# Finer-grained start of the first projection: weight panel 0 in six pieces, x loads re-interleaved, warm-up matmuls on constant operands, first contraction chunks issued by hand

A Trainium2 kernel in Tile, reviewed for correctness before it was run.

## The reference

~~~python
import math
import jax, jax.numpy as jnp
from jax import lax
import numpy as np
D_MODEL = 1024
BATCH = 1
SEQ = 512
DEPTH = 1
CHUNK = 64
Q_BLOCK = 128
N_MEM = 256
MIX_WIDTH = D_MODEL
FOX_WIDTH = MIX_WIDTH // 2
HGRN_WIDTH = MIX_WIDTH - FOX_WIDTH
FOX_HEAD_DIM = 64
FOX_HEADS = FOX_WIDTH // FOX_HEAD_DIM
HGRN_KEY_DIM = 128
HGRN_HEADS = HGRN_WIDTH // HGRN_KEY_DIM
HGRN_VAL_DIM = HGRN_WIDTH // HGRN_HEADS
X_HEADS = 4
X_HEAD_DIM = D_MODEL // X_HEADS
D_FF = 4 * D_MODEL
EPS = 1e-6
SPLITS = (FOX_WIDTH, FOX_WIDTH, FOX_WIDTH, FOX_HEADS, HGRN_WIDTH, HGRN_WIDTH, HGRN_WIDTH, HGRN_WIDTH)
IN_COLS = sum(SPLITS)
kernel_name = "hymba_fox_hgrn2_memory_block"
def rmsnorm(x, g):
    xf = x.astype(jnp.float32)
    y = xf * lax.rsqrt(jnp.mean(xf * xf, axis=-1, keepdims=True) + EPS)
    return (y * g.astype(jnp.float32)).astype(x.dtype)
def fox_attention(q, k, v, log_f):
    b_, h_, s_, d_ = q.shape
    nb = s_ // Q_BLOCK
    scale = 1.0 / math.sqrt(d_)
    F = jnp.cumsum(log_f, axis=-1)
    qb = q.reshape(b_, h_, nb, Q_BLOCK, d_).transpose(2, 0, 1, 3, 4)
    Fb = F.reshape(b_, h_, nb, Q_BLOCK).transpose(2, 0, 1, 3)
    pos = jnp.arange(s_, dtype=jnp.int32).reshape(nb, Q_BLOCK)
    key_pos = jnp.arange(s_, dtype=jnp.int32)
    def block(args):
        qi, Fi, pi = args
        s = jnp.einsum('bhqd,bhkd->bhqk', qi, k).astype(jnp.float32) * scale
        s = s + Fi[..., None] - F[:, :, None, :]
        mask = pi[:, None] >= key_pos[None, :]
        s = jnp.where(mask, s, -jnp.inf)
        p = jax.nn.softmax(s, axis=-1)
        return jnp.einsum('bhqk,bhkd->bhqd', p.astype(v.dtype), v)
    out = lax.map(block, (qb, Fb, pos))
    return out.transpose(1, 2, 0, 3, 4).reshape(b_, h_, s_, d_)
def hgrn2_chunkwise(q, f_logit, i, lb):
    b_, s_, _ = q.shape
    n_c = s_ // CHUNK
    def heads(t, d):
        return t.astype(jnp.float32).reshape(b_, n_c, CHUNK, HGRN_HEADS, d).transpose(1, 0, 3, 2, 4)
    lbh = lb.astype(jnp.float32).reshape(HGRN_HEADS, 1, HGRN_KEY_DIM)
    f = lbh + (1.0 - lbh) * jax.nn.sigmoid(heads(f_logit, HGRN_KEY_DIM))
    kk = 1.0 - f
    g = jnp.log(f)
    qq = jax.nn.silu(heads(q, HGRN_KEY_DIM))
    ii = heads(i, HGRN_VAL_DIM)
    causal = jnp.tril(jnp.ones((CHUNK, CHUNK), dtype=bool))
    def step(state, inp):
        qc, kc, ic, gc = inp
        bcum = jnp.cumsum(gc, axis=2)
        diff = bcum[:, :, :, None, :] - bcum[:, :, None, :, :]
        decay = jnp.exp(jnp.where(causal[:, :, None], diff, -jnp.inf))
        attn = jnp.einsum('bhtd,bhsd,bhtsd->bhts', qc, kc, decay)
        intra = jnp.einsum('bhts,bhsv->bhtv', attn, ic)
        inter = jnp.einsum('bhtd,bhdv->bhtv', qc * jnp.exp(bcum), state)
        b_last = bcum[:, :, -1]
        k_dec = kc * jnp.exp(b_last[:, :, None, :] - bcum)
        new_state = jnp.exp(b_last)[..., None] * state + jnp.einsum('bhsd,bhsv->bhdv', k_dec, ic)
        return new_state, intra + inter
    s0 = jnp.zeros((b_, HGRN_HEADS, HGRN_KEY_DIM, HGRN_VAL_DIM), jnp.float32)
    _, outs = lax.scan(step, s0, (qq, kk, ii, g))
    return outs.transpose(1, 0, 3, 2, 4).reshape(b_, s_, HGRN_HEADS, HGRN_VAL_DIM)
def memory_cross_attention(h, mem_n, w_q, w_kv, w_o):
    b_, s_, _ = h.shape
    m_ = mem_n.shape[1]
    q = (h @ w_q).reshape(b_, s_, X_HEADS, X_HEAD_DIM)
    kv = mem_n @ w_kv
    k, v = jnp.split(kv, 2, axis=-1)
    k = k.reshape(b_, m_, X_HEADS, X_HEAD_DIM)
    v = v.reshape(b_, m_, X_HEADS, X_HEAD_DIM)
    s = jnp.einsum('bshd,bmhd->bhsm', q, k).astype(jnp.float32) / math.sqrt(X_HEAD_DIM)
    p = jax.nn.softmax(s, axis=-1)
    o = jnp.einsum('bhsm,bmhd->bshd', p.astype(v.dtype), v).reshape(b_, s_, D_MODEL)
    return o @ w_o
def setup_inputs(seed: int = 0) -> dict:
    key = jax.random.key(seed)
    ks = jax.random.split(key, 20)
    nrm = lambda k, shape, s: jax.random.normal(k, shape, jnp.float32) * s
    gain = lambda k, shape: 1.0 + 0.02 * jax.random.normal(k, shape, jnp.float32)
    return {
        "x": nrm(ks[0], (BATCH, SEQ, D_MODEL), 1.0),
        "mem": nrm(ks[1], (BATCH, N_MEM, D_MODEL), 1.0),
        "norm_mix_g": gain(ks[2], (DEPTH, D_MODEL)),
        "w_in": nrm(ks[3], (DEPTH, D_MODEL, IN_COLS), D_MODEL ** -0.5),
        "fox_f_bias": 1.0 + 0.1 * jax.random.normal(ks[4], (DEPTH, FOX_HEADS), jnp.float32),
        "hgrn_lb_logits": nrm(ks[5], (DEPTH + 1, HGRN_WIDTH), 0.1),
        "hgrn_norm_g": gain(ks[6], (DEPTH, HGRN_VAL_DIM)),
        "w_out": nrm(ks[7], (DEPTH, MIX_WIDTH, D_MODEL), MIX_WIDTH ** -0.5),
        "norm_x_g": gain(ks[8], (DEPTH, D_MODEL)),
        "norm_mem_g": gain(ks[9], (DEPTH, D_MODEL)),
        "w_xq": nrm(ks[10], (DEPTH, D_MODEL, D_MODEL), D_MODEL ** -0.5),
        "w_xkv": nrm(ks[11], (DEPTH, D_MODEL, 2 * D_MODEL), D_MODEL ** -0.5),
        "w_xo": nrm(ks[12], (DEPTH, D_MODEL, D_MODEL), D_MODEL ** -0.5),
        "norm_ff_g": gain(ks[13], (DEPTH, D_MODEL)),
        "w1": nrm(ks[14], (DEPTH, D_MODEL, D_FF), D_MODEL ** -0.5),
        "w2": nrm(ks[15], (DEPTH, D_FF, D_MODEL), D_FF ** -0.5),
        "final_norm_g": gain(ks[16], (D_MODEL,)),
    }
def reference(x, mem, norm_mix_g, w_in, fox_f_bias, hgrn_lb_logits, hgrn_norm_g, w_out,
              norm_x_g, norm_mem_g, w_xq, w_xkv, w_xo, norm_ff_g, w1, w2, final_norm_g):
    b_, s_, _ = x.shape
    lbs = jnp.cumsum(jax.nn.softmax(hgrn_lb_logits.astype(jnp.float32), axis=0), axis=0)
    split_idx = list(np.cumsum(SPLITS)[:-1])
    h = x
    for l in range(DEPTH):
        hn = rmsnorm(h, norm_mix_g[l])
        proj = hn @ w_in[l]
        fq, fk, fv, ff, gq, gf, gi, gg = jnp.split(proj, split_idx, axis=-1)
        to_heads = lambda t: t.reshape(b_, s_, FOX_HEADS, FOX_HEAD_DIM).transpose(0, 2, 1, 3)
        log_f = jax.nn.log_sigmoid((ff + fox_f_bias[l]).astype(jnp.float32)).transpose(0, 2, 1)
        fox_out = fox_attention(to_heads(fq), to_heads(fk), to_heads(fv), log_f)
        fox_out = fox_out.transpose(0, 2, 1, 3).reshape(b_, s_, FOX_WIDTH)
        rec = hgrn2_chunkwise(gq, gf, gi, lbs[l])
        rec = rmsnorm(rec, hgrn_norm_g[l]) * jax.nn.silu(
            gg.astype(jnp.float32).reshape(b_, s_, HGRN_HEADS, HGRN_VAL_DIM))
        rec = rec.reshape(b_, s_, HGRN_WIDTH).astype(h.dtype)
        h = h + jnp.concatenate([fox_out, rec], axis=-1) @ w_out[l]
        mem_n = rmsnorm(mem, norm_mem_g[l])
        h = h + memory_cross_attention(rmsnorm(h, norm_x_g[l]), mem_n, w_xq[l], w_xkv[l], w_xo[l])
        u = rmsnorm(h, norm_ff_g[l]) @ w1[l]
        h = h + jnp.square(jax.nn.relu(u)) @ w2[l]
    return rmsnorm(h, final_norm_g)
_drawn_inputs = setup_inputs
def setup_inputs(seed=0):
    import zlib
    import numpy as np
    out = dict(_drawn_inputs(seed))
    spreads = {}
    factors = {'norm_mix_g': 3.644,
     'fox_f_bias': 2.781,
     'hgrn_lb_logits': 8.0,
     'hgrn_norm_g': 6.769,
     'norm_x_g': 8.0,
     'norm_mem_g': 8.0,
     'norm_ff_g': 11.574,
     'final_norm_g': 8.212}
    for name, (base, spread) in spreads.items():
        noise = np.random.default_rng([zlib.crc32(name.encode()), seed]).standard_normal(out[name].shape)
        drawn = base * np.exp(spread * noise) if base else spread * noise
        out[name] = __import__('jax').numpy.asarray(drawn.astype(out[name].dtype))
    for name, factor in factors.items():
        out[name] = (out[name] * factor).astype(out[name].dtype)
    return out
~~~

## The kernel before

This version passed the check below.

Parts that the change does not touch are left out, as marked.

~~~python
from collections import deque
from contextlib import ExitStack, nullcontext
import concourse.bass as bass
import concourse.tile as tile
from concourse import mybir
from concourse._compat import with_exitstack
from concourse.masks import make_identity
F32 = mybir.dt.float32
R = mybir.dt.float32r
U8 = mybir.dt.uint8
AF = mybir.ActivationFunctionType
ALU = mybir.AluOpType
AX = mybir.AxisListType
P = 128
S = 512
NT = S // P
D = 1024
KC = D // P
M = 256
WT = 256
FH = 8
FD = 64
DFF = 4096
HG = 512
EPS = 1e-6
H1, H2, B0 = 1.0, 1.6, 3.0
GF = 5
WARM, WARM2 = 7, 4
P1, P2, P3, P4, PW, PE7 = 20, 20, 20, 10, -20, 40
MT, NF = 2, 1
F1, F2, F3, F4, B1 = 1.6, 3.2, 1.5, 1.0, 2.0
FX = (4.4, 4.4, 5.4, 5.4), (3.3, 3.9, 4.5, 5.1)
X1, X2, X3, X4 = 1.5, 2.0, 1.5, 2.0
NEG = -3.0e38
SEVEN = (1, 2, 3, 4, 5, 6, 7)
RAWS, HB, LOADS = 5, 4, 8
COPIES = {12: 2, 19: 1, 20: 0, 24: 1}
PACE = (164.0, 4.7), (301.0, 11.5)
@with_exitstack
def emit(
    ctx: ExitStack,
    tc: tile.TileContext,
    x: bass.AP,
    mem: bass.AP,
    norm_mix_g: bass.AP,
    w_in: bass.AP,
# ... lines 47 to 60 left out
):
    nc = tc.nc
    te, ve, ac, gp = nc.tensor, nc.vector, nc.scalar, nc.gpsimd
    x, mem, w_in, w_out = x[0], mem[0], w_in[0], w_out[0]
    w_xq, w_xkv, w_xo, w1, w2 = w_xq[0], w_xkv[0], w_xo[0], w1[0], w2[0]
    out = out[0]
    cp = ctx.enter_context(tc.tile_pool(name="cp", bufs=1))
    wrp = ctx.enter_context(tc.tile_pool(name="wrp", bufs=2))
    whp = ctx.enter_context(tc.tile_pool(name="whp", bufs=4))
    wlp = ctx.enter_context(tc.tile_pool(name="wlp", bufs=4))
    ap_ = ctx.enter_context(tc.tile_pool(name="ap", bufs=4))
    s4p = ctx.enter_context(tc.tile_pool(name="s4p", bufs=12))
    k4p = ctx.enter_context(tc.tile_pool(name="k4p", bufs=4))
    q2p = ctx.enter_context(tc.tile_pool(name="q2p", bufs=4))
    t4p = ctx.enter_context(tc.tile_pool(name="t4p", bufs=1))
    t2p = ctx.enter_context(tc.tile_pool(name="t2p", bufs=10))
    s3p = ctx.enter_context(tc.tile_pool(name="s3p", bufs=3))
    smp = ctx.enter_context(tc.tile_pool(name="smp", bufs=16))
    drp = ctx.enter_context(tc.tile_pool(name="drp", bufs=1, space=bass.MemoryType.DRAM))
    mmp = ctx.enter_context(tc.tile_pool(name="mmp", bufs=3, space=bass.MemoryType.PSUM))
    pvp = ctx.enter_context(tc.tile_pool(name="pvp", bufs=1, space=bass.MemoryType.PSUM))
    scp = ctx.enter_context(tc.tile_pool(name="scp", bufs=2, space=bass.MemoryType.PSUM))
    trp = ctx.enter_context(tc.tile_pool(name="trp", bufs=2, space=bass.MemoryType.PSUM))
    def act_tile(name):
        return ap_.tile([P, KC, S], R, tag="act", name=name)
    def s4(shape, name, dt=F32):
        return s4p.tile([P] + shape, dt, tag="s4", name=name)
    def k4(shape, name, dt=F32):
        return k4p.tile([P] + shape, dt, tag="k4", name=name)
    def q2(name):
        return q2p.tile([P, S], R, tag="q2", name=name)
    def t4(name):
        return t4p.tile([P, D], F32, tag="t4", name=name)
    def t2(name, dt=F32, shape=(S,)):
        return t2p.tile([P] + list(shape), dt, tag="t2", name=name)
    def sm(n, name):
        if n > 8:
            return s3p.tile([P, n], F32, tag="s3", name=name, padded_shape=[P, 32])
        return smp.tile([P, n], F32, tag="sm", name=name, padded_shape=[P, 8])
    def mm(name, shape=(S,)):
        return mmp.tile([P] + list(shape), F32, tag="mm", name=name)
    def pvt(name):
        return pvp.tile([P, S], F32, tag="pv", name=name)
    def sc(name, shape=(S,)):
        return scp.tile([P] + list(shape), F32, tag="sc", name=name)
    def tr(name, shape=(S,)):
        return trp.tile([P] + list(shape), F32, tag="tr", name=name)
# ... lines 108 to 111 left out
    def wide(w, *n0s):
# ... lines 113 to 116 left out
        ]
    specs = []
    for n0 in (2056, 2312, 1544, 1800, 1024):
        specs.append(panel(w_in, n0))
    GORDER = ("1", "5", "6", "3", "7", "2", "4")
    def block0(rc):
        r, c = int(rc[0]), int(rc[1])
        return w_in[r * S : (r + 1) * S, 2568 + c * S : 2568 + (c + 1) * S].rearrange("(k p) n -> p k n", p=P)
    specs += [lambda name=name: product_unit(name) for name in GORDER]
    specs[4].append((slice(WT, WT + FH), w_in[:, 1536:1544].rearrange("(k p) n -> p k n", p=P)))
    def pair(p):
        return [
            (slice(0, P), w_in[:, p * P : (p + 1) * P].rearrange("(k p) n -> p k n", p=P)),
            (slice(P, 2 * P), w_in[:, 512 + p * P : 512 + (p + 1) * P].rearrange("(k p) n -> p k n", p=P)),
        ]
    specs += [pair(0), pair(1), panel(w_in, 1024 + WT), pair(2), *wide(w_xkv, D), pair(3), *wide(w_xkv, D + S)]
    LATE = len(specs)
    for j in range(4):
        specs.append(panel(w_xkv, j * WT))
    for j in range(4):
        specs.append(panel(w_out, j * WT))
    for j in range(2):
        specs.append(panel(w_xq, j * WT))
    QORDER = [(1, name) for name in "1562743"]
    QFIRST = len(specs)
    specs += [lambda g=g, n=n: q_unit(g, n) for g, n in QORDER]
    for j in range(4):
        specs.append(panel(w_xo, j * WT))
    NG = DFF // HG
    stream = []
    state = {"used": 0, "halves": 0}
    copies, copied = deque(), set()
    UW, UK = WT + FH, KC // 2
    def new_parts(shape, name):
        pad = [P, UK * (UW + FH)]
        hi = whp.tile([P, shape[0] * shape[1]], R, tag="wh", name=f"wh{name}", padded_shape=pad)
        lo = wlp.tile([P, shape[0] * shape[1]], R, tag="wl", name=f"wl{name}", padded_shape=pad)
        return [t.rearrange("p (k n) -> p k n", k=shape[0]) for t in (hi, lo)]
    order_only = mybir.DependencyInfo(mybir.DependencyClass.NoSync, mybir.DependencyReason.DATA)
    at_split, pinned = {}, {}
    def behind(at, first, why):
        tc.add_manual_dep(at.ins, first.ins.name, order_only, reason=why)
# ... lines 159 to 181 left out
    def load_unit(name, spec, ks, parts=1, between=None):
        nw = max(sl.stop for sl, _ in spec)
        uk = ks.stop - ks.start
        hi, lo = new_parts([uk, nw], name)
        state["halves"] += 1
        if len(stream) >= LATE and state["halves"] % 3 == 0:
            raw_ = t4(f"wr{name}")
        else:
            raw_ = wrp.tile([P, uk * nw], F32, tag="wr", name=f"wr{name}", padded_shape=[P, UK * UW])
        raw_ = raw_.rearrange("p (k n) -> p k n", k=uk)
        nk = uk // parts
        splits = []
        for q in range(parts):
            qs, src_ks = slice(q * nk, (q + 1) * nk), slice(ks.start + q * nk, ks.start + (q + 1) * nk)
            for sl, src in spec:
                dma = nc.sync.dma_start(raw_[:, qs, sl], src[:, src_ks, :])
                if len(stream) == 4:
                    tc.keep_in_program_order(dma)
            if between is not None:
                between(q)
            for _ in range(next((n for at, n in reversed(COPIES.items()) if len(stream) >= at), 0)):
                if copies:
                    tc.keep_in_program_order(copies.popleft()())
            splits.append(split_of(hi[:, qs, :], lo[:, qs, :], raw_[:, qs, :], name))
        return (hi, lo), splits
    def load_next(parts=2, between=None):
        i = len(stream)
        if i >= len(specs):
            return []
        if callable(specs[i]):
            return specs[i]()
        units, splits = [], []
        uk = specs[i][0][1].shape[1] // 2
        for n in range(2):
            note = None if between is None else (lambda q, n=n: between(n * parts // 2 + q))
            unit, some = load_unit(f"{i}{'ab'[n]}", specs[i], slice(n * uk, (n + 1) * uk), parts // 2, note)
            units.append(unit)
            splits += some
        stream.append(tuple([u[x] for u in units] for x in range(2)))
        return splits
    raw0, sums7 = {}, []
    def load_block(name, rc, tiles):
        raw0[name] = tiles
        for u, t in enumerate(tiles):
            tc.keep_in_program_order(nc.sync.dma_start(t, block0(rc)[:, 2 * u : 2 * u + 2, :]))
    def early_sum():
        load_block("5", "00", [s4p.tile([P, 2, S], F32, tag="s4", name=f"wrs5{u}") for u in "ab"])
        for u in range(2):
            tc.keep_in_program_order(gp.dma_start(raw0["5"][u], block0("01")[:, 2 * u : 2 * u + 2, :], accum_op=ALU.add))
    def second_sum():
        t = t4("wrs6b").rearrange("p (k n) -> p k n", k=2)
        load_block("6", "11", [s4p.tile([P, 2, S], F32, tag="s4", name="wrs6a"), t])
        for u in range(2):
            tc.keep_in_program_order(gp.dma_start(raw0["6"][u], raw0["5"][u], accum_op=ALU.add, max_dma_last_dim=2048))
# ... lines 236 to 241 left out
    def product_unit(name):
        names = [f"{len(stream)}{u}" for u in "ab"]
        parts = [new_parts([2, S], n) for n in names]
        stream.append(tuple([u[x] for u in parts] for x in range(2)))
        if name in "13":
            pad = [P, UK * UW]
            tiles = [wrp.tile([P, 2 * S], F32, tag="wr", name=f"wr0{name}{u}", padded_shape=pad) for u in "ab"]
            load_block(name, "00" if name == "1" else "11", [t.rearrange("p (k n) -> p k n", k=2) for t in tiles])
        if name == "1":
            for k in range(4):
                t = q2p.tile([P, S], F32, tag="q2", name=f"wrs7{k}")
# ... lines 253 to 255 left out
        for u in range(2):
            hi, lo = parts[u]
            if name == "7":
                jobs += [split_of(hi[:, k, :], lo[:, k, :], sums7[2 * u + k]) for k in range(2)]
# ... lines 260 to 264 left out
        if name in "24":
            jobs += [lambda: tc.keep_in_program_order(copies.popleft()())] * 4
        if name == "3":
            jobs.append(lambda: load_block("5", "10", raw0["5"]))
        return jobs
    def parts_of(i):
        return 1 if QFIRST <= i < QFIRST + len(QORDER) else 2
    q_raw = {}
    def q_unit(g, name):
# ... lines 274 to 277 left out
        else:
            if name == "6":
                raw = q_raw[g] = s4([UK, WT], f"wrq{g}{name}")
            else:
# ... lines 282 to 284 left out
                else:
                    raw = wrp.tile([P, D], F32, tag="wr", name=f"wrq{g}{name}", padded_shape=[P, UK * UW])
# ... lines 287 to 293 left out
        if name == "6":
            jobs.append(lambda: tc.keep_in_program_order(gp.dma_start(raw, block_q(g, "10"), accum_op=ALU.add)))
        return jobs
    def next_panel():
        while len(stream) < len(specs) and sum(parts_of(i) for i in range(state["used"], len(stream) + 1)) <= 4:
            for split in load_next():
                with ahead(PW):
                    split()
        r = stream[state["used"]]
        state["used"] += 1
        return r
    def chunk(t, k, sl):
        if isinstance(t, list):
            n = KC // len(t)
            return t[k // n][:, k % n, sl]
        return t[:, k, sl]
    def gemm_fm(ps, wt, col, ahi, alo, n=S, order=range(KC), begun=False, late=False):
        whi, wlo = wt
        sl = slice(col, col + P)
        for n_, k in enumerate(order):
            hi, lo = chunk(ahi, k, slice(0, n)), chunk(alo, k, slice(0, n))
            wh, wl = chunk(whi, k, sl), chunk(wlo, k, sl)
            (wb, lo), (wc, hc) = ((wl, hi), (wh, lo)) if late else ((wh, lo), (wl, hi))
            te.matmul(ps, wh, hi, start=n_ == 0 and not begun, stop=False)
            te.matmul(ps, wb, lo, start=False, stop=False)
            at = te.matmul(ps, wc, hc, start=False, stop=k == order[-1])
            yield presum.tick(3 * n / 2400, at)
    def gemm_tm(ps, wt, ahi, alo, tb, nk=KC):
        whi, wlo = wt
        sl = slice(tb * P, (tb + 1) * P)
        for k in range(nk):
            hi, lo = chunk(ahi, k, sl), chunk(alo, k, sl)
            n = whi[0].shape[2]
            wh, wl = chunk(whi, k, slice(0, n)), chunk(wlo, k, slice(0, n))
            te.matmul(ps, hi, wh, start=k == 0, stop=False)
            te.matmul(ps, hi, wl, start=False, stop=False)
            at = te.matmul(ps, lo, wh, start=False, stop=k == nk - 1)
            yield presum.tick(3 * n / 2400, at)
    def gemm_wide(pss, ahi, alo, done):
        for half in range(2):
            whi, wlo = next_panel()
            for u in range(2):
                for tb, ps in enumerate(pss):
                    sl = slice(tb * P, (tb + 1) * P)
                    for kk in range(2):
                        k = 4 * half + 2 * u + kk
                        hi, lo = chunk(ahi, k, sl), chunk(alo, k, sl)
                        te.matmul(ps, hi, whi[u][:, kk, :], start=k == 0, stop=False)
                        te.matmul(ps, hi, wlo[u][:, kk, :], start=False, stop=False)
                        at = te.matmul(ps, lo, whi[u][:, kk, :], start=False, stop=k == KC - 1)
                        yield presum.tick(3 * S / 2400, at)
                    if k == KC - 1:
                        done(tb, ps)
    def ahead(n):
# ... lines 348 to 370 left out
            self.credit = max(self.credit, 0.0)
    def fill_rest(fl):
        while fl.q:
            yield fl.step()
    fill = Fill()
    def run_now(gen):
        for _ in gen:
            pass
    ctx.enter_context(tc.manual_schedule(engines={mybir.EngineType.PE}))
    ident = cp.tile([P, P], F32, name="ident")
    make_identity(nc, ident)
    xt = ap_.tile([P, NT, D], F32, tag="act", name="xt")
    gmr = t2("gmr", F32, (P,))[0:KC, :]
    ac.dma_start(gmr, norm_mix_g[0].rearrange("(k p) -> k p", p=P))
    def load_x(g, n=WT):
        gs = slice(g, g + n)
        nc.sync.dma_start(xt[:, :, gs], x[:, gs].rearrange("(t p) n -> p t n", p=P))
    def more_x(q):
        if q == 0:
            load_x(P, P)
        if q < 3:
            load_x((q + 1) * WT)
    load_x(0, P)
    zero = t2("zero", mybir.dt.bfloat16)
    ve.memset(zero, 0.0)
    act0 = sm(1, "act0")
    ac.activation(act0, zero[:, 0:1], AF.Identity)
    first = load_next(4, more_x)
    rows = t2("rows", F32, (P,))[0:33, :]
    for r, src in ((0, norm_x_g), (8, norm_mem_g), (16, norm_ff_g)):
        nc.sync.dma_start(rows[r : r + 8, :], src[0].rearrange("(k p) -> k p", p=P))
    nc.sync.dma_start(rows[24:25, :], hgrn_norm_g)
    nc.sync.dma_start(rows[25:33, :], hgrn_lb_logits.rearrange("r (k p) -> (r k) p", p=P))
    warm = pvt("warm")
    for _ in range(WARM):
        te.matmul(warm, zero[:, 0:P], zero, start=True, stop=True)
    mhalf = cp.tile([P, 16], F32, name="mhalf")
    ve.memset(mhalf, -0.5)
    def rstd_of(ms, n, name, r=None, scale=1.0):
        e = sm(n, name + "e")
        gp.tensor_scalar(e, ms, scale, EPS, op0=ALU.mult, op1=ALU.add)
        if r is None:
            r = sm(n, name)
        gp.tensor_tensor(r, e, mhalf[:, 0:n], op=ALU.pow)
        return r
    def norm_rows(t, name):
        ms = sm(2, name + "m")
        for i in range(2):
            junk = t2(f"{name}j{i}")
            ac.activation(junk, t[:, i * S : (i + 1) * S], AF.Square, scale=1.0 / 32.0, accum_out=ms[:, i : i + 1])
        ve.tensor_tensor(ms[:, 0:1], ms[:, 0:1], ms[:, 1:2], ALU.add)
        r = rstd_of(ms[:, 0:1], 1, name + "r")
        ve.tensor_scalar(t, t, r, None, op0=ALU.mult)
    mlev = (1, 2, 4, 8, 16, 32, 64)
    mku = cp.tile([P, 2, 6, 32], U8, name="mku")
# ... lines 426 to 436 left out
    id64 = cp.tile([P, 64], F32, name="id64")
    gp.tensor_tensor(id64, ident[:, 0:64], ident[:, 64:128], op=ALU.add)
    tri = cp.tile([P, 2, P], F32, name="tri")
    gp.memset(tri, 1.0)
    gp.affine_select(out=tri[:, 0, :], in_=tri[:, 0, :], compare_op=ALU.is_ge, fill=0.0, base=0, pattern=[[1, P]], channel_multiplier=-1)
    park = ap_.tile([P, KC, S], F32, tag="act", name="park")
    parked = set()
    hn_hi, hn_lo = act_tile("hn_hi"), act_tile("hn_lo")
    xTd = drp.tile([4, P, 2, S], F32, name="xTd")
    SUMS = {"5": ("00", "01"), "7": ("01", "11"), "6": ("11", "5")}
# ... lines 447 to 459 left out
    def sum_jobs(kind, g):
        block = {"u": block1, "d": block2, "q": block_q}[kind]
        shape = [P, 2, S] if kind == "d" else [P, UK, WT]
        for name in SUMS:
            wsum[kind, g, name] = drp.tile(shape, F32, name=f"ws{kind}{g}{name}")
# ... lines 465 to 468 left out
        def sums():
            for name, (_, b) in SUMS.items():
# ... lines 471 to 474 left out
                yield gp.dma_start(wsum[kind, g, name], src, accum_op=ALU.add, **more)
        return [lambda name=name: first(name) for name in SUMS], sums()
    class Presum:
        def __init__(self):
            self.jobs, self.spent, self.next, self.at = deque(), 0.0, PACE[0][0], None
        def emit(self):
            while self.jobs:
                dma = next(self.jobs[0], None)
                if dma is None:
                    self.jobs.popleft()
                    continue
                sync = mybir.DependencyInfo(mybir.DependencyClass.Sync, mybir.DependencyReason.DATA)
                tc.add_manual_dep(dma.ins, self.at.ins.name, sync, reason="presum")
                if self.spent >= PACE[-1][0]:
# ... lines 489 to 491 left out
                return dma
        def tick(self, us, at):
            self.spent, self.at = self.spent + us, at
            while self.jobs and self.spent >= self.next:
                gap = next(gap for begin, gap in reversed(PACE) if self.next >= begin)
                if gap is None:
                    self.next = min(begin for begin, _ in PACE if begin > self.next)
                    continue
                self.emit()
                self.next += gap
            return us
    presum = Presum()
    sets = [sum_jobs("q", 1)]
    for g in range(DFF // HG):
        if g + 1 in SEVEN:
            sets.append(sum_jobs("u", g + 1))
        sets.append(sum_jobs("d", g))
    copies.extend(sets[0][0])
    for i in range(1, len(sets), 2):
        for some in zip(*(c for c, _ in sets[i : i + 2])):
            copies.extend(some)
    presum.jobs.extend(j for _, j in sets)
    ms0 = sm(NT, "ms0")
    gv = cp.tile([P, 33], F32, name="gv")
    lmx, lden = sm(4, "lmx"), sm(4, "lden")
    le = cp.tile([P, 2, 4], F32, name="le")
    lb, oml = cp.tile([P, 4], F32, name="lb"), cp.tile([P, 4], F32, name="oml")
    xps = {}
    def x_T(c):
        xps[c] = (tr, sc, pvt)[(0, 0, 1, 1, 2, 0, 0, 1)[c]](f"xn{c}")
        for tb in range(NT):
            te.transpose(xps[c][:, tb * P : (tb + 1) * P], xt[:, tb, c * P : (c + 1) * P], ident)
    def x_hi(c):
        ac.activation(hn_hi[:, c, :], xps[c], AF.Identity, scale=g_mix[:, c : c + 1])
    def x_lo(c):
        ve.scalar_tensor_tensor(hn_lo[:, c, :], xps[c], g_mix[:, c : c + 1], f(hn_hi[:, c, :]), op0=ALU.mult, op1=ALU.subtract)
    def x_park(c):
        part, dst = c // 2, park[:, c, :]
        if c % 2 == 0:
            ac.activation(dst, xps[c], AF.Copy)
        else:
            ve.tensor_copy(dst, xps[c])
        parked.add(c)
        if c ^ 1 in parked:
            gp.dma_start(xTd[part], park[:, 2 * part : 2 * part + 2, :])
    def x_sq(tb):
        junk = s4([D], f"x0j{tb}")
        if tb < 2:
            ac.activation(junk, xt[:, tb, :], AF.Square, scale=1.0 / 32.0, accum_out=ms0[:, tb : tb + 1])
        else:
            ve.tensor_tensor_reduce(out=junk, in0=xt[:, tb, :], in1=xt[:, tb, :], scale=1.0 / D, scalar=0.0, op0=ALU.mult, op1=ALU.add, accum_out=ms0[:, tb : tb + 1])
    gmp = pvt("gmp")[:, 0:KC]
    te.transpose(gmp, gmr, ident[0:KC, 0:KC])
    g_mix = cp.tile([P, KC], F32, name="g_mix")
    with tc.manual_schedule(engines={mybir.EngineType.Activation, mybir.EngineType.DVE}):
        ve.tensor_copy(g_mix, gmp)
        x_T(0)
        warm = mm("warm2")
        for _ in range(WARM2):
            te.matmul(warm, zero[:, 0:P], zero, start=True, stop=True)
        first[0]("v")
        x_hi(0)
        x_lo(0)
        first[0]("l")
        wt0 = stream[0]
        state["used"] = 1
        gfps = [mm(f"gf{i}") for i in range(2)]
        def first_rows(w, a, start):
            for i in range(2):
                te.matmul(gfps[i], chunk(w, 0, slice(i * P, (i + 1) * P)), a[:, 0, :], start=start, stop=False)
        first_rows(wt0[0], hn_hi, True)
        x_T(1)
        x_hi(1)
        x_lo(1)
        first_rows(wt0[0], hn_lo, False)
        first_rows(wt0[1], hn_hi, False)
        gfg = [gemm_fm(gfps[i], wt0, i * P, hn_hi, hn_lo, order=range(1, KC), begun=True) for i in range(2)]
        second = []
        def l_soft():
            gps = sc("gps", (33,))
            te.transpose(gps, rows, ident[0:33, 0:33])
            ve.tensor_copy(gv, gps)
            ve.tensor_tensor(lmx, gv[:, 25:29], gv[:, 29:33], ALU.max)
            ve.tensor_tensor(le, gv[:, 25:33].rearrange("p (r k) -> p r k", r=2), lmx.unsqueeze(1).to_broadcast([P, 2, 4]), ALU.subtract)
            ac.activation(le, le, AF.Exp)
            ve.tensor_tensor(lden, le[:, 0, :], le[:, 1, :], ALU.add)
            ve.reciprocal(lden, lden)
            ve.tensor_tensor(lb, le[:, 0, :], lden, ALU.mult)
            ve.tensor_scalar(oml, lb, -1.0, 1.0, op0=ALU.mult, op1=ALU.add)
        jobs = (
            (first[1],),
            (lambda: x_park(0), lambda: x_park(1), first[2]),
            (first[3], lambda: second.extend(load_next())),
            (lambda: x_sq(0), lambda: x_park(3)),
            (lambda: x_park(2), lambda: second[0]("h"), lambda: x_sq(2)),
            (lambda: x_sq(1), lambda: second[0]("l"), lambda: x_sq(3)),
            (lambda: second[1]("hl"), l_soft),
            (),
        )
        for c in range(KC):
            for g in gfg if c else ():
                next(g)
            if c + 2 < KC:
                x_T(c + 2)
                x_hi(c + 2)
                x_lo(c + 2)
            for job in jobs[c]:
                job()
        for g in gfg:
            assert next(g, None) is None
        wt1 = stream[1]
        state["used"] = 2
        third = load_next()
        gfps.append(mm("gf2"))
        gf2 = gemm_fm(gfps[2], wt1, 0, hn_hi, hn_lo)
        for _ in range(GF):
            next(gf2)
        r0t = cp.tile([P, 2, NT], F32, name="r0")
        r0, r16 = r0t[:, 0, :], r0t[:, 1, :]
        rstd_of(ms0, NT, "r0", r0)
        fb = cp.tile([P, FH], F32, name="fb")
        gp.tensor_copy(fb[:, 0:NT], r0)
        gp.dma_start(fb, fox_f_bias[0].partition_broadcast(P))
# ... lines 615 to 617 left out
        rbc = cp.tile([P, S], F32, name="rbc")
        ve.tensor_copy(rbc, pb)
        x_park(7)
        run_now(gf2)
        gfps.append(mm("gf3"))
        gf3 = gemm_fm(gfps[3], wt1, P, hn_hi, hn_lo)
        Fg, Mv, Sa, Ag = [], [], [], []
        for hp in range(2):
# ... lines 626 to 633 left out
        def gate(h):
            ve.tensor_tensor(sg[h], gfps[h], rbc, ALU.mult)
            ac.activation(sg[h], sg[h], AF.Sigmoid)
        def forget(h):
            F_ = Fg[h // 2][:, h % 2, :]
            ac.activation(F_, sg[h], AF.Identity, scale=oml[:, h : h + 1], bias=lb[:, h : h + 1])
            ac.activation(kt_(h), F_, AF.Identity, scale=-1.0, bias=1.0)
        x_park(4)
        x_park(6)
        gate(0)
        gate(1)
        x_park(5)
        third[0]()
        third[1]()
# ... lines 648 to 659 left out
    def token_sums():
        for c in range(KC):
            ac.activation(park[:, c, :], park[:, c, :], AF.Identity, scale=g_mix[:, c : c + 1])
        A1a, A2a, A1b, A2b = (park[:, ks, h] for ks in (slice(0, 4), slice(4, 8)) for h in (h1, h2))
# ... lines 664 to 669 left out
    def token_parts():
# ... lines 671 to 676 left out
        for name, ks, h in (("1", slice(0, 4), h1), ("2", slice(4, 8), h1), ("4", slice(4, 8), h2)):
            hsum[name] = hn_hi[:, ks, h], hn_lo[:, ks, h]
    for hp in range(2):
        wt = next_panel()
# ... lines 681 to 687 left out
        for j in range(2):
            h = 2 * hp + j
            ps = mm(f"gq{h}")
            run_now(gemm_fm(ps, wt, j * P, hn_hi, hn_lo))
            ve.tensor_tensor(qt_(h), ps, rbc, ALU.mult)
            at = ac.activation(qt_(h), qt_(h), AF.Silu)
    split_behind("5a", "h", at)
    def proj_tm(dst, n0, func, name):
        wt = next_panel()
        for tp in range(2):
            ps = mm(f"{name}{n0}{tp}", (2, WT))
            for j in range(2):
                yield from gemm_tm(ps[:, j, :], wt, hn_hi, hn_lo, 2 * tp + j)
            for j in range(2):
                tb = 2 * tp + j
                ac.activation(dst(tb, n0), ps[:, j, :], func, scale=r0[:, tb : tb + 1])
    def proj_wide(dsts, func, name):
        pss = [mm(f"{name}{tb}") for tb in range(NT - 1)] + [pvt(f"{name}3")]
        n = S // len(dsts)
        def done(tb, ps):
            for i, dst in enumerate(dsts):
                ac.activation(dst(tb), ps[:, i * n : (i + 1) * n], func, scale=r0[:, tb : tb + 1])
        yield from gemm_wide(pss, hn_hi, hn_lo, done)
    iv = [s4([2, S], f"iv{t}") for t in range(2)]
    gg = []
# ... lines 713 to 715 left out
    def proj_ff():
        wt = next_panel()
        dst = new_fv()
        for tb in range(NT):
            ps = mm(f"gi0{tb}", (WT + FH,))
            yield from gemm_tm(ps, wt, hn_hi, hn_lo, tb)
            ac.activation(dst(tb), ps[:, 0:WT], AF.Identity, scale=r0[:, tb : tb + 1])
            ve.scalar_tensor_tensor(z3[:, tb, :], ps[:, WT : WT + FH], r0[:, tb : tb + 1], fb, op0=ALU.mult, op1=ALU.add)
    def new(lst, name):
        lst.extend((k4 if name == "gg" else s4)([2, S], f"{name}{t}") for t in range(2))
        return
        yield
    def new_fv():
        t = s4([NT, WT], f"fv{len(fvt)}")
        fvt.append(t)
        return lambda tb, n0=0: t[:, tb, :]
    U, W = [], []
    def seven(names):
        def tok(ts, tb):
            return ts[tb // 2][:, tb % 2, :]
        def done(name, t, ps):
            if name == "1":
                ac.activation(tok(iv, t), ps, AF.Identity, scale=r0[:, t : t + 1])
            elif name == "2":
                ve.scalar_tensor_tensor(tok(iv, t), ps, r0[:, t : t + 1], tok(iv, t), op0=ALU.mult, op1=ALU.add)
            elif name == "4":
                ac.activation(tok(iv, 2 + t), ps, AF.Identity, scale=r0[:, 2 + t : 3 + t])
            elif name in "56":
                ac.activation(tok(gg, t + (2 if name == "5" else 0)), ps, AF.Copy)
            else:
# ... lines 746 to 749 left out
        for name in names:
            if name == "1":
                U.extend((mm("gU0"), pvt("gU1")))
            elif name == "5":
                W.extend(mm(f"gW{t}") for t in range(2))
            pss = U if name in "1674" else W
            whi, wlo = next_panel()
            xh, xl = hsum[name]
            for u in range(2):
                for t, ps in enumerate(pss):
                    ts_ = slice(t * P, (t + 1) * P)
                    for kk in range(2):
                        k = 2 * u + kk
                        hi, lo, begin, end = xh[:, k, ts_], xl[:, k, ts_], name in "125" and k == 0, k == 3
                        te.matmul(ps, hi, whi[u][:, kk, :], start=begin, stop=False, skip_group_check=True)
                        te.matmul(ps, hi, wlo[u][:, kk, :], start=False, stop=False, skip_group_check=True)
                        at = te.matmul(ps, lo, whi[u][:, kk, :], start=False, stop=end, skip_group_check=True)
                        yield presum.tick(3 * S / 2400, at)
                    if u == 1:
                        done(name, t, ps)
# ... lines 770 to 792 left out
    Ft = cp.tile([P, NT, FH], F32, name="Ft")
    Fd = drp.tile([FH, S], F32, name="Fd")
# ... lines 795 to 831 left out
    for li, m in enumerate(mlev):
# ... lines 833 to 840 left out
        for hp in range(2):
            M_ = Mv[hp]
# ... lines 843 to 845 left out
            for c in range(NT):
                for o in range(0, P, 2 * w):
                    rhs = bass.AP(M_.tensor, M_.offset + c * P + o + m, [list(M_.ap[0]), [S - m, 2], [2 * m, w // m], [1, m]])
                    te.matmul(ps[o : o + 2 * w, c].rearrange("p u (b m) -> p u b m", m=m), mix[:, c, o : o + 2 * w], rhs, start=True, stop=True)
            lvs.append(ps)
        if li == 6:
            gate_rows()
        for hp, ps in enumerate(lvs):
            F_ = Fg[hp]
# ... lines 855 to 861 left out
            else:
                A_ = s4([8, P], f"A{hp}")
# ... lines 864 to 871 left out
            for t, first in ((Sa[hp], 0), (Mv[hp], m)):
                step, back = (S + m, S - m) if first == 0 else (S - m, S + m)
                part = bass.AP(t.tensor, t.offset + first, [list(t.ap[0]), [step, 2], [2 * m, S // (2 * m)], [1, m]])
                by = bass.AP(F_.tensor, F_.offset + m - first, [list(F_.ap[0]), [back, 2], [2 * m, S // (2 * m)], [0, m]])
                ve.tensor_tensor(part, part, by, ALU.mult)
            fv = halves(F_.rearrange("p h t -> p (h t)"), m)
# ... lines 878 to 882 left out
    def keys_behind():
        if 1 in at_k and 1 in at_step:
            order_only = mybir.DependencyInfo(mybir.DependencyClass.NoSync, mybir.DependencyReason.DATA)
            tc.add_manual_dep(at_k[1].ins, at_step[1].ins.name, order_only, reason="first step first")
    def copies_behind():
# ... lines 888 to 1102 left out
    LATER = {(0, 1): ("16a",), (2, 1): ("21a",)}
# ... lines 1104 to 1191 left out
    load_hT()
    def residual(src_hi, src_lo, g, dst, name, ssq, order, nlast, after=None, hooks={}, open_end=False):
        ps_, gens = {}, {}
        def open_(c):
# ... lines 1196 to 1261 left out
    def x1_sums():
# ... lines 1263 to 1266 left out
        def step(c0, h, op):
            for k in range(UK):
                at = ve.scalar_tensor_tensor(d[:, k, :], hTc(c0 + k)[:, h], g_x[:, c0 + k : c0 + k + 1], d[:, k, :], op0=ALU.mult, op1=op)
                if (c0, h) == (UK, h1):
                    behind(at, at_max[0, 0], "first maximum first")
        def parts(name, sign):
            hi, lo = x1s[name]
            ac.activation(hi, d, AF.Copy, scale=sign)
# ... lines 1275 to 1452 left out
    HS = S // 2
    units, raws, copyY, unit_q = {}, {}, {}, deque()
    sqs, comb, hbs = {}, {}, {}
    PRODUCTS = ("1", "5", "6", "2", "7", "3", "4")
    SPLITS = ("1", "6", "5", "2", "7", "3", "4")
    CLOSING = ("1", "5", "6", "2", "3", "7", "4")
    FIRST = ("1", "2", "5", "6", "7", "3", "4")
    QUAD = {"1": "00", "2": "10", "3": "11"}
    raw_n = [0]
    def raw_tile(name):
# ... lines 1463 to 1465 left out
        if raw_n[0] % RAWS in (0, 2):
            return wrp.tile([P, D], F32, tag="wr", name=f"wr{name}", padded_shape=[P, UK * UW])
        return s4([D], f"wr{name}")
    load_q = deque()
    def add_unit(key, shape):
# ... lines 1471 to 1474 left out
        def load():
# ... lines 1476 to 1487 left out
            if (kind, g) == ("u", 1):
                tc.keep_in_program_order(dma)
                order_only = mybir.DependencyInfo(mybir.DependencyClass.NoSync, mybir.DependencyReason.DATA)
                tc.add_manual_dep(dma.ins, first_dma[-1].ins.name, order_only, reason="first group first")
            box.append(raw)
        def prep():
# ... lines 1494 to 1497 left out
            with ahead(0 if late else PW):
                split = split_of(unit[0], unit[1], box[0])()
                if late:
                    order_only = mybir.DependencyInfo(mybir.DependencyClass.NoSync, mybir.DependencyReason.DATA)
                    tc.add_manual_dep(split.ins, copyY[g].ins.name, order_only, reason="copy first")
# ... lines 1503 to 1508 left out
    def add_first(part):
        name = f"u0{part}"
        rc = {"1": "00", "2": "10", "5": "01", "6": "11"}.get(part)
        def load():
# ... lines 1513 to 1517 left out
            if rc[1] == "0":
                raw = wrp.tile([P, D], F32, tag="wr", name=f"wr{name}", padded_shape=[P, UK * UW])
# ... lines 1520 to 1540 left out
    def down_units(gs):
        for name in CLOSING if gs[-1] == NG - 1 else PRODUCTS:
            for g in gs:
                add_unit(("d", g, name), [2, S])
    def unit(*key):
        while key not in units:
            unit_q.popleft()[1]()
# ... lines 1548 to 1663 left out
    def x_view(c, n, h):
        if c > 5:
            return x67[c][:, h].unsqueeze(1)
        return hT[c // 2][:, c % 2 : c % 2 + n, h]
    def x_dif(name, first, second, op, chunks):
        t = xd[name]
        for c in chunks[::2]:
# ... lines 1671 to 1708 left out
    def behind_w4(at, n):
        order_only = mybir.DependencyInfo(mybir.DependencyClass.NoSync, mybir.DependencyReason.DATA)
        tc.add_manual_dep(at.ins, at_w4[n].ins.name, order_only, reason="first group first")
# ... lines 1712 to 1734 left out
    PLAN = {
# ... lines 1736 to 1743 left out
    def mlp_down(gs):
        end = gs[-1] == NG - 1
        banks = {}
        for name in CLOSING if end else PRODUCTS:
# ... lines 1748 to 1752 left out
            for g, t in [(g, t) for t in range(2) for g in gs] if rows_first else [(g, t) for g in gs for t in range(2)]:
# ... lines 1754 to 1774 left out
                for rows, half, sign in goes:
                    with ahead(0 if end else PE7):
                        at = add_to(ps, rows, half, t, sign)
                    if rows_first and t == 0:
                        order_only = mybir.DependencyInfo(mybir.DependencyClass.NoSync, mybir.DependencyReason.DATA)
                        tc.add_manual_dep(at.ins, at_lo[0].ins.name, order_only, reason="last low half first")
# ... lines 1781 to 1786 left out
    def last_product(gs, banks):
# ... lines 1788 to 1797 left out
        with tc.manual_schedule(engines={mybir.EngineType.Activation, mybir.EngineType.DVE}):
# ... lines 1799 to 1803 left out
            for tb, (half, o, r_) in enumerate(deferred):
# ... lines 1805 to 1807 left out
                tc.add_manual_dep(at.ins, at_u0[0].ins.name, order_only, reason="product 4 first")
# ... lines 1809 to 1849 left out
    FINAL = (("2", 0), ("7", 1), ("3", 0))
# ... lines 1851 to 1898 left out
    gfin = [q2p.tile([P, S], F32, tag="q2", name=f"gfin{i}") for i in range(2)]
# ... lines 1900 to 1949 left out
    e2 = cp.tile([P, NT], F32, name="e2")
    eps3 = cp.tile([P, NT], F32, name="eps3")
# ... lines 1952 to 1983 left out
_INS = ['x', 'mem', 'norm_mix_g', 'w_in', 'fox_f_bias', 'hgrn_lb_logits', 'hgrn_norm_g', 'w_out', 'norm_x_g', 'norm_mem_g', 'w_xq', 'w_xkv', 'w_xo', 'norm_ff_g', 'w1', 'w2', 'final_norm_g']
_OUTS = [((1, 512, 1024), 'float32')]
def kernel(**inputs):
# ... lines 1987 to 1993 left out
    for name in _INS:
        a = _np.ascontiguousarray(inputs[name])
        arrays[f"in_{name}_dram"] = a
        args.append(nc.dram_tensor(f"in_{name}_dram", a.shape, _mybir.dt.from_np(a.dtype), kind="ExternalInput").ap())
    for i, (shape, dtype) in enumerate(_OUTS):
        dt = _mybir.dt.from_np(_np.dtype(dtype))
        args.append(nc.dram_tensor(f"out_{i}_dram", shape, dt, kind="ExternalOutput").ap())
# ... lines 2001 to 2006 left out
~~~

## The change

The change tries to start the first real matmuls sooner. The first weight panel is loaded and split one 128-row chunk at a time for its first half and two at a time for its second. The x column loads are cut to match and interleaved with those pieces. PE warm-up uses built-in constants of 1.0, so it need not wait for a memset, and only two filler matmuls remain after the first transpose. Contraction chunks 0 to 2 of the first two gate outputs are issued explicitly, high halves first, and the generator takes over at chunk 3.

~~~diff
--- before.py
+++ after.py
@@ -24,9 +24,9 @@
 HG = 512
 EPS = 1e-6
 H1, H2, B0 = 1.0, 1.6, 3.0
 GF = 5
-WARM, WARM2 = 7, 4
+WARM, WARM2 = 7, 2
 P1, P2, P3, P4, PW, PE7 = 20, 20, 20, 10, -20, 40
 MT, NF = 2, 1
 F1, F2, F3, F4, B1 = 1.6, 3.2, 1.5, 1.0, 2.0
 FX = (4.4, 4.4, 5.4, 5.4), (3.3, 3.9, 4.5, 5.1)
@@ -203,19 +203,19 @@
                 if copies:
                     tc.keep_in_program_order(copies.popleft()())
             splits.append(split_of(hi[:, qs, :], lo[:, qs, :], raw_[:, qs, :], name))
         return (hi, lo), splits
-    def load_next(parts=2, between=None):
+    def load_next(parts=(1, 1), between=None):
         i = len(stream)
         if i >= len(specs):
             return []
         if callable(specs[i]):
             return specs[i]()
         units, splits = [], []
         uk = specs[i][0][1].shape[1] // 2
         for n in range(2):
-            note = None if between is None else (lambda q, n=n: between(n * parts // 2 + q))
-            unit, some = load_unit(f"{i}{'ab'[n]}", specs[i], slice(n * uk, (n + 1) * uk), parts // 2, note)
+            note = None if between is None else (lambda q, at=sum(parts[:n]): between(at + q))
+            unit, some = load_unit(f"{i}{'ab'[n]}", specs[i], slice(n * uk, (n + 1) * uk), parts[n], note)
             units.append(unit)
             splits += some
         stream.append(tuple([u[x] for u in units] for x in range(2)))
         return splits
@@ -385,26 +385,27 @@
     def load_x(g, n=WT):
         gs = slice(g, g + n)
         nc.sync.dma_start(xt[:, :, gs], x[:, gs].rearrange("(t p) n -> p t n", p=P))
     def more_x(q):
-        if q == 0:
-            load_x(P, P)
         if q < 3:
-            load_x((q + 1) * WT)
+            load_x((q + 1) * P, P)
+        elif q < 5:
+            load_x((q - 1) * WT)
     load_x(0, P)
     zero = t2("zero", mybir.dt.bfloat16)
     ve.memset(zero, 0.0)
     act0 = sm(1, "act0")
     ac.activation(act0, zero[:, 0:1], AF.Identity)
-    first = load_next(4, more_x)
+    first = load_next((4, 2), more_x)
     rows = t2("rows", F32, (P,))[0:33, :]
     for r, src in ((0, norm_x_g), (8, norm_mem_g), (16, norm_ff_g)):
         nc.sync.dma_start(rows[r : r + 8, :], src[0].rearrange("(k p) -> k p", p=P))
     nc.sync.dma_start(rows[24:25, :], hgrn_norm_g)
     nc.sync.dma_start(rows[25:33, :], hgrn_lb_logits.rearrange("r (k p) -> (r k) p", p=P))
-    warm = pvt("warm")
+    warm = mm("warm")
+    one_w, one_x = (nc.const_aps.tensor(1.0, [P, n], mybir.dt.bfloat16) for n in (P, S))
     for _ in range(WARM):
-        te.matmul(warm, zero[:, 0:P], zero, start=True, stop=True)
+        te.matmul(warm, one_w, one_x, start=True, stop=True)
     mhalf = cp.tile([P, 16], F32, name="mhalf")
     ve.memset(mhalf, -0.5)
     def rstd_of(ms, n, name, r=None, scale=1.0):
         e = sm(n, name + "e")
@@ -545,28 +546,28 @@
     g_mix = cp.tile([P, KC], F32, name="g_mix")
     with tc.manual_schedule(engines={mybir.EngineType.Activation, mybir.EngineType.DVE}):
         ve.tensor_copy(g_mix, gmp)
         x_T(0)
-        warm = mm("warm2")
         for _ in range(WARM2):
-            te.matmul(warm, zero[:, 0:P], zero, start=True, stop=True)
-        first[0]("v")
+            te.matmul(warm, one_w, one_x, start=True, stop=True)
+        first[0]("vl")
         x_hi(0)
         x_lo(0)
-        first[0]("l")
         wt0 = stream[0]
         state["used"] = 1
         gfps = [mm(f"gf{i}") for i in range(2)]
-        def first_rows(w, a, start):
+        def rows_of(c, w, a, begin=False):
             for i in range(2):
-                te.matmul(gfps[i], chunk(w, 0, slice(i * P, (i + 1) * P)), a[:, 0, :], start=start, stop=False)
-        first_rows(wt0[0], hn_hi, True)
+                at = te.matmul(gfps[i], chunk(w, c, slice(i * P, (i + 1) * P)), a[:, c, :], start=begin, stop=False)
+            return at
+        rows_of(0, wt0[0], hn_hi, True)
         x_T(1)
         x_hi(1)
+        first[1]("vl")
         x_lo(1)
-        first_rows(wt0[0], hn_lo, False)
-        first_rows(wt0[1], hn_hi, False)
-        gfg = [gemm_fm(gfps[i], wt0, i * P, hn_hi, hn_lo, order=range(1, KC), begun=True) for i in range(2)]
+        rows_of(0, wt0[1], hn_hi)
+        rows_of(0, wt0[0], hn_lo)
+        gfg = [gemm_fm(gfps[i], wt0, i * P, hn_hi, hn_lo, order=range(3, KC), begun=True) for i in range(2)]
         second = []
         def l_soft():
             gps = sc("gps", (33,))
             te.transpose(gps, rows, ident[0:33, 0:33])
@@ -578,22 +579,30 @@
             ve.reciprocal(lden, lden)
             ve.tensor_tensor(lb, le[:, 0, :], lden, ALU.mult)
             ve.tensor_scalar(oml, lb, -1.0, 1.0, op0=ALU.mult, op1=ALU.add)
         jobs = (
-            (first[1],),
-            (lambda: x_park(0), lambda: x_park(1), first[2]),
-            (first[3], lambda: second.extend(load_next())),
-            (lambda: x_sq(0), lambda: x_park(3)),
+            (),
+            (lambda: x_park(0), lambda: x_park(1)),
+            (first[4], lambda: second.extend(load_next())),
+            (first[5], lambda: x_sq(0), lambda: x_park(3)),
             (lambda: x_park(2), lambda: second[0]("h"), lambda: x_sq(2)),
             (lambda: x_sq(1), lambda: second[0]("l"), lambda: x_sq(3)),
             (lambda: second[1]("hl"), l_soft),
             (),
         )
         for c in range(KC):
-            for g in gfg if c else ():
+            if c in (1, 2):
+                rows_of(c, wt0[0], hn_hi)
+                rows_of(c, wt0[1], hn_hi)
+                at = rows_of(c, wt0[0], hn_lo)
+                for _ in range(2):
+                    presum.tick(3 * S / 2400, at)
+            for g in gfg if c > 2 else ():
                 next(g)
             if c + 2 < KC:
                 x_T(c + 2)
+                if c < 2:
+                    first[c + 2]()
                 x_hi(c + 2)
                 x_lo(c + 2)
             for job in jobs[c]:
                 job()
~~~

## The check

The check is the build for the chip, then a run in the instruction-level simulator with its race detector on. The run must end, and the outputs must be finite and agree with the reference within bounds. The ways it can end:

A. it passes
B. a data race: two accesses to the same memory (SBUF, PSUM or DRAM) that nothing orders, a PSUM bank conflict among them
C. a semaphore race: a wait that different increments can meet, or an increment or clear that is not ordered with a wait and can change what the wait sees
D. deadlock or hang: instructions wait on each other for ever, whether the build finds the cycle, the simulator stops, or the run times out
E. NaN or inf turns up in an output or on the way
F. wrong values: finite, but they differ from the reference by more than the check allows
G. a read of memory that was never written or still holds another tile's data, or an access out of bounds
H. the build refuses the kernel: no space, an operand or instruction that the hardware rules do not allow, or a check of the builder such as low-precision accumulation
I. the chip stops the program with an error

## The review, before the run

**Raw weight slots (least trusted).** Tag `wr` has two slots.
- Panel 0 holds both, as halves a and b. `second.extend(load_next())` now runs in `jobs[2]`, one job before `first[5]`, the last reader of half b.
- Panel 1's half a needs `first[0..3]`, all emitted by trip c=1. Its half b must wait for `first[5]` in `jobs[3]`.
- On the in-order ACT and DVE queues, everything ahead of `first[5]` needs only x, panel 0 and xps banks, besides `g_mix` and `ident`. The first use of panel 1 is `second[0]("h")` in `jobs[4]`, and half b is first read by `second[1]("hl")` in `jobs[6]`.
- No cycle forms: the DMA waits and then proceeds.

**Weight pieces against their readers.** Half a has four chunks in four parts, so `nk` is 1. Half b has two parts with `nk` 2. `first` therefore has six entries, covering k = 0, 1, 2, 3, 4–5 and 6–7.
- `first[0]` and `first[1]` precede the loop. `first[2]` and `first[3]` come from `first[c + 2]()` at c=0 and c=1.
- `first[4]` is in `jobs[2]` and `first[5]` in `jobs[3]`.
- PE reads k=1 at c=1, k=2 at c=2, k=3 at c=3, k=4 at c=4 and k=6 at c=6. Each split is written in the code before its reader, so Tile orders it.

**x loads.** The columns are 0–128 up front, then q=0: 128–256, q=1: 256–384, q=2: 384–512, q=3: 512–768, q=4: 768–1024. q=5 does nothing. `at=sum(parts[:n])` gives offsets 0 and 4, bound per lambda. All 1024 columns are covered exactly once.

**Accumulation in gf0 and gf1.** Only `rows_of(0, wt0[0], hn_hi, True)` starts the group. Chunks 0, 1 and 2 each get the same three products as before.
- `order=range(3, KC)` yields five times, and the loop calls `next` at c=3 to 7.
- The stop flag falls at k=7, and the closing assert finds the generator empty.
- gf0 and gf1 sit in separate banks, so no start flag clears the other's bits.

**PSUM slots.** The `mm` order was warm2, gf0, gf1, gf2, gf3. It is now warm, gf0, gf1, gf2, gf3, so the pressure is the same.
- Nothing reads `warm`. gf2 reuses its bank behind PE work only.
- `pv` now begins with `gmp`. x_T(4) takes it after the `g_mix` copy.
- x_T(5) and x_T(6) need `x_park(0)` and `x_park(1)` from `jobs[1]`. x_T(7) needs one of `x_park(3)` from `jobs[3]` and `x_park(2)` from `jobs[4]`. `gps` needs the other. All are emitted earlier.

**Constant operands.** `nc.const_aps.tensor(1.0, [P, n], mybir.dt.bfloat16)` must exist and be initialised before PE reads it. Both operands are bf16, and repeating one element along the free dimension is an ordinary step-0 pattern. The output is 128.0 in fp32, within one bank at 512 columns. The remaining doubt is whether the builder provides a bf16 1.0 and orders its initialisation for PE. The kernel already passes immediates such as `bias=1.0`, but that does not prove this dtype.

**Split modes.** `"vl"` is a new combination. `"v"`, `"l"` and `"hl"` were all used before, so per-letter handling is likely, though the body of `split_of` is not shown.

**Other callers.** The visible `load_next()` calls use the default. `(1, 1)` gives one part per half, as the old `2 // 2` did, so the number of `copies` popped per panel is unchanged.

**Presum pacing.** Before: 7 chunks × 2 generators = 14 ticks. Now: 2 chunks × 2 ticks + 5 × 2 = 14 ticks of the same length, with `at` a real matmul. Later DRAM accumulates fire at the same modelled times.

**Uninitialised reads and numerics.** `zero` is still memset and now feeds only `act0`. Products and precision are unchanged; only the order of summation within chunk 0 differs.

Chances: A 88%, B 2%, C 1%, D 3%, E 0.5%, F 1.5%, G 1%, H 2.5%, I 0.5%.
Forecast: A.

## The result

The version passed the check. It also gave the right result on a Trainium2 chip.

## Which parts matter

Each of these was run through the same check:

- the change without its part at lines 28 to 28 (from `WARM, WARM2 = 7, 4`) of the kernel before: passed the check
- the change without its part at lines 404 to 555 (from `warm = pvt("warm")`) of the kernel before: passed the check

## Why

**Two raw slots, three halves in play.** `wrp` has `bufs=2`, and panel 0 takes both slots. `second.extend(load_next())` stands in `jobs[2]`, so the load of panel 1's half b comes earlier in the code than `first[5]` in `jobs[3]`, the last reader of the slot it needs. The load is the waiter; the holder is panel 0's half b, freed by that later split.

This does not close a cycle. ACT and DVE keep program order here, and nothing ahead of `first[5]` needs panel 1. Its first users are `second[0]("h")` in `jobs[4]`, on half a, and `second[1]("hl")` in `jobs[6]`, on half b. Had `second[1]` been placed ahead of `first[5]` on the same queue, split, load and slot would have waited in a ring. That variant is not run.

**Piece count against index.** `load_next((4, 2), more_x)` makes six splits, for chunks 0, 1, 2, 3, 4–5 and 6–7. `first[0]` and `first[1]` stand before the loop, `first[2]` and `first[3]` in trips 0 and 1, `first[4]` and `first[5]` at the ends of trips 2 and 3. PE first reads those chunks before the loop and in trips 1, 2, 3, 4 and 6, always later in the code.

The new default `(1, 1)` keeps two splits per panel, as `2 // 2` did. A default of `(2, 2)` would have made four, and `second[0]` and `second[1]` would have covered only half a of panel 1. Not run.

**x columns.** `at=sum(parts[:n])` gives offsets 0 and 4, so `more_x` sees q from 0 to 5. The loads start at columns 128, 256, 384, 512 and 768, after the first at 0. A missing range would leave part of `xt` unwritten for the transposes and for `x_sq`.

**Accumulation.** Only `rows_of(0, wt0[0], hn_hi, True)` starts the groups. Chunks 0, 1 and 2 each get high by high, low weight by high, and high weight by low. The generator takes the five chunks of `range(3, KC)`, and `next(g)` runs in trips 3 to 7.

A range of the wrong length would stop the build. `range(1, KC)` leaves chunks over for `assert next(g, None) is None`, and `range(4, KC)` runs out inside the loop. A product left out of `rows_of` has no such guard.

**Warm-up and banks.** `warm` takes one of three `mm` slots, `gf0` and `gf1` the others, as `warm2` did before. Nothing reads `warm`, and `gf2` starts its own group. The run without the part from `warm = pvt("warm")`, whose lines reach to the old `first[0]("l")` and so also put back the separate `first[0]("v")` and `first[0]("l")`, passed, and so did the run without the new `WARM2`. Neither part is needed for the pass, and neither breaks it.

**Pacing.** Two trips of two ticks plus five steps of two generators give 14 ticks, as 7 × 2 did. At 0.64 each they sum to about 9, far below the first `PACE` entry of 164.0, so no accumulate is issued here.

**Not settled.** The finer loads and the hand-issued chunks were not run apart from each other. The body of `split_of` is left out, so which engines each mode letter uses cannot be read. Because no one reads `warm`, finite outputs do not by themselves show that the bf16 constants held 1.0.

## On a chip

The version gave the right result on the chip, so correctness there is shown for that run. By the Trainium skill's page "PSUM — Partial Sum Buffer", a kernel inherits whatever accumulate bits earlier work left; the visible groups here open with a start flag, in the code. Whether the shorter warm-up still raises the PE clock in time is shown by nothing above.

## The review in hindsight

The forecast was right. The deciding step was the slot trace: it found that the panel 1 load now precedes `first[5]` in the code, and then showed that everything ahead of `first[5]` on the in-order queues "needs only x, panel 0 and xps banks", besides `g_mix` and `ident`, so nothing of panel 1. The table of six splits against the trips that read them closed the other serious risk.

One statement is wrong: "only the order of summation within chunk 0 differs". Chunks 1 and 2 used to go through `gemm_fm`, whose default order puts the high-weight by low product second and the low-weight by high product third. `rows_of` now issues them the other way round in trips 1 and 2 as well. The effect is only a reordering of an fp32 sum, so the forecast did not depend on it.

The pacing argument was sound: `presum.next` starts at 164.0, far above what these ticks add up to, and the equal count keeps the running `spent`, and so the later firing points, where they were.

## What to carry to other kernels

When a prefetch is moved ahead of the last reader of the slot it will take, list what stands before that reader on each in-order queue, and check that none of it needs the prefetched data. When a load is cut into more pieces, write out piece, split index and first reading trip, and check the default for the other callers. When the head of a contraction is unrolled by hand, count start flags, products per chunk and generator steps; a bare `next` and an exhaustion assert guard the number of steps, but not which chunks they take, nor a missing product.
